# A change to a kernel

A Trainium2 kernel in Tile for eight cores. Each change is traced through the code before it is run; then its result is given, and at the end why.

## The inputs

From the reference program:

~~~python
D_MODEL = 1024
BATCH = 1
SEQ = 256
DEPTH = 2
HEAD_DIM = 64
ROPE_THETA = 10000.0
NORM_EPS = 1e-6
Q_BLOCK = 128
NEG_INF = -1e30
NSA_Q_HEADS = 8
NSA_KV_HEADS = 2
NSA_GROUP = NSA_Q_HEADS // NSA_KV_HEADS
N_BRANCH = 3
CMP_LEN = 32
CMP_STRIDE = 16
CMP_HIDDEN = 256
SLC_LEN = 64
SLC_TOPN = 16
WIN_LEN = 512
FORCE_BONUS = 1e4
DIL_PAIRS = ((128, 1), (512, 4), (2048, 16))
DIL_N_GROUPS = len(DIL_PAIRS)
DIL_HEADS_PER_GROUP = 4
DIL_SLOT_HEADS = DIL_N_GROUPS * DIL_HEADS_PER_GROUP
DIL_MAX_WINDOW = max(w for w, _ in DIL_PAIRS)
SB_HEADS = D_MODEL // HEAD_DIM
D_FF = 2816
CONV_WIDTH = 3
NSA_Q_COLS = NSA_Q_HEADS * HEAD_DIM
NSA_KV_COLS = 2 * N_BRANCH * NSA_KV_HEADS * HEAD_DIM
NSA_GATE_COLS = NSA_Q_HEADS * N_BRANCH
DIL_COLS = 3 * DIL_SLOT_HEADS * HEAD_DIM
EVEN_IN = NSA_Q_COLS + NSA_KV_COLS + NSA_GATE_COLS + DIL_COLS
EVEN_OUT = NSA_Q_HEADS * HEAD_DIM + DIL_HEADS_PER_GROUP * HEAD_DIM
ODD_IN = 3 * SB_HEADS * HEAD_DIM
ODD_OUT = SB_HEADS * HEAD_DIM
def setup_float32(seed: int = 0) -> dict:
    key = jax.random.key(0)
    ks = jax.random.split(key, 13)
    n_even = (DEPTH + 1) // 2
    n_odd = DEPTH // 2
    f32 = jnp.float32
    def w(k, shape, fan_in):
        return jax.random.normal(k, shape, f32) * fan_in ** -0.5
    return {
        'x': jax.random.normal(ks[0], (BATCH, SEQ, D_MODEL), f32),
        'norm_g': 1.0 + 0.05 * jax.random.normal(ks[1], (DEPTH, 4, D_MODEL), f32),
        'even_w_in': w(ks[2], (n_even, D_MODEL, EVEN_IN), D_MODEL),
        'even_w_out': w(ks[3], (n_even, EVEN_OUT, D_MODEL), EVEN_OUT),
        'cmp_pe': 0.02 * jax.random.normal(ks[4], (n_even, 2, CMP_LEN, HEAD_DIM), f32),
        'cmp_w1': w(ks[5], (n_even, 2, CMP_LEN * HEAD_DIM, CMP_HIDDEN), CMP_LEN * HEAD_DIM),
        'cmp_w2': w(ks[6], (n_even, 2, CMP_HIDDEN, HEAD_DIM), CMP_HIDDEN),
        'odd_w_in': w(ks[7], (n_odd, D_MODEL, ODD_IN), D_MODEL),
        'odd_w_out': w(ks[8], (n_odd, ODD_OUT, D_MODEL), ODD_OUT),
        'ffn_w_up': w(ks[9], (DEPTH, D_MODEL, 2 * D_FF), D_MODEL),
        'ffn_conv_w': w(ks[10], (DEPTH, CONV_WIDTH, 2 * D_FF), CONV_WIDTH),
        'ffn_conv_b': 0.02 * jax.random.normal(ks[11], (DEPTH, 2 * D_FF), f32),
        'ffn_w_down': w(ks[12], (DEPTH, D_FF, D_MODEL), D_FF),
    }
def setup_float32(seed=0):
    import zlib
    import numpy as np
    out = dict(_drawn_inputs(seed))
    spreads = {}
    factors = {}
    for name, (base, spread) in spreads.items():
        noise = np.random.default_rng([zlib.crc32(name.encode()), seed]).standard_normal(out[name].shape)
        drawn = base * np.exp(spread * noise) if base else spread * noise
        out[name] = jnp.asarray(drawn.astype(out[name].dtype))
    for name, factor in factors.items():
        out[name] = (out[name] * factor).astype(out[name].dtype)
    return out
def setup_inputs():
    return {k: jnp.asarray(v).astype(jnp.bfloat16) for k, v in setup_float32(0).items()}
~~~

## The kernel

This version passes the check below.

~~~python
import numpy as np
import ml_dtypes
from concourse import mybir
import concourse.bass as bass
F32 = mybir.dt.float32
BF = mybir.dt.bfloat16
AF = mybir.ActivationFunctionType
OP = mybir.AluOpType
AX = mybir.AxisListType
GROUPS = [list(range(8))]
EPS = 1e-6
NEG = -1e30
UP_T = ((0, 128), (128, 128), (256, 96))
SHARED = dict(send=4, junk=1, dgf=2, xcs=3, dg=8, cvt=6, ge=2, glu=2, P3=2, hg2=2, yg=2, ygg=1, u=1, v=1, r2=2, hs=4,
              t=1, h=2, y2=1, hx=1, M=1, m2=1)
def input_shard_spec():
    return {"ffn_w_down": (None, ("core_a", "core_b", "hbm"), None), "cmp_w1": (None, None, None, "hbm")}
def _tables():
    inv = np.power(10000.0, -np.arange(32, dtype=np.float64) / 32)
    d = np.arange(128) % 32
    def cs(pos):
        ang = np.float32(pos)[None, :] * np.float32(inv)[:, None]
        return np.cos(ang)[d], np.sin(ang)[d]
    nat = {}
    rot = np.zeros((128, 128))
    for b in (0, 64):
        for i in range(32):
            rot[b + i + 32, b + i] = -1
            rot[b + i, b + i + 32] = 1
    nat["rot"] = rot
    c, s = cs(np.arange(16) * 16 + 31)
    nat["ccos"], nat["csin"] = c, s
    i = np.arange(128)
    n = np.arange(16)
    for ti in range(2):
        nat["mcmp%d" % ti] = np.where((n[None, :] * 16 + 31 > i[:, None] + 128 * ti) | (n[None, :] == 15), NEG, 0)
    nat["val"] = np.stack([(i >= 31) * 1.0, np.ones(128)], 1)
    dij = i[:, None] - i[None, :]
    c, s = cs(np.arange(256))
    tabs, m0 = [], []
    for p in range(8):
        A = np.zeros((2, 128, 256))
        for b, rope in ((0, p in (0, 1, 4, 5)), (64, p < 4)):
            A[0, b:b + 64] = c[:64] if rope else 1.0
            A[1, b:b + 64] = s[:64] if rope else 0.0
        f = 0.125 if p < 3 else 1.0
        B = np.stack([c * f if p < 5 else c * 0 + 1, s * f if p < 5 else s * 0])
        tabs.append(np.concatenate([A, B]).transpose(1, 0, 2))
    nat["m12"] = np.concatenate([np.where((dij >= 0) & (dij % q == 0), 0, NEG) for q in (2, 8)], 1)
    nat["qcs"] = np.concatenate([c, s], 1) * 0.125
    for hf in range(2):
        dlt = (2 * i + hf)[:, None] - np.arange(256)[None, :]
        m0.append(np.where((dlt >= 0) & (dlt <= 128), 0, NEG))
    return nat, np.stack(tabs), np.stack(m0)
def _pack(d):
    off, pos, arrs = {}, 0, []
    for k, v in d.items():
        w = v.shape[1]
        wp = (w + 15) // 16 * 16
        a = np.zeros((128, wp), np.float32)
        a[:, :w] = v
        arrs.append(a)
        off[k] = (pos, w)
        pos += wp
    return np.concatenate(arrs, 1), off
def kernel(tc, ins, outs):
    nc = tc.nc
    pid = nc.partition_id()
    grp = pid // 4
    kind = (pid // 2) % 2
    half = pid % 2
    slot = pid // 2
    nat, tabs, m0 = _tables()
    natb, noff = _pack(nat)
    bfn = ml_dtypes.bfloat16
    nat_d = nc.inline_tensor(natb.astype(bfn), name="cnat")
    tab_d = nc.inline_tensor(tabs.astype(bfn), name="ctab")
    m0_d = nc.inline_tensor(m0.astype(bfn), name="cm0")
    NW = natb.shape[1]
    with tc.sbuf_pool(name="w", bufs=1) as wp, tc.sbuf_pool(name="a", bufs=1) as ap, \
         tc.psum_pool(name="ps", bufs=8) as pp:
        cnt = [0]
        def sb(shape, dt=BF, name=None):
            if name in SHARED:
                return ap.tile(shape, dt, name=name, tag=name, bufs=SHARED[name])
            cnt[0] += 1
            return ap.tile(shape, dt, name="%s_%d" % (name or "t", cnt[0]))
        def ps(shape, dt=F32):
            return pp.tile(shape, dt, name="ps", tag="ps")
        def wt(shape, name, dt=BF):
            return wp.tile(shape, dt, name=name)
        def gate_on(t, ev):
            if ev is not None:
                nc.gpsimd.tensor_copy(t, ev)
        def inst(r):
            return getattr(r, "ins", r)
        LE = "natural_log_exp_and_others"
        nc.scalar.preload_act_table_set(LE)
        kvr = wt([64, 8, 2, 256], "kvr")
        dr = wt([64, 8, 128], "dr")
        crecv = wt([64, 8, 16], "crecv")
        orecvs = [wt([128, 8, 32], "orecv%d" % i) for i in range(2)]
        hTs = [wt([128, 2, 256], "hT%d" % i) for i in range(12)]
        frecvs = [wt([128, 8, 64], "frecv%d" % i) for i in range(8)]
        fr = wt([32, 2, 8, 512], "fr")
        land = [kvr, dr, crecv, fr] + orecvs + hTs + frecvs
        opened = tc.collective(replica_groups=GROUPS, shared_outs=[l[:] for l in land], sems=len(land) + 1)
        cc = opened.__enter__()
        sent = [0]
        order = tc.manual_schedule()
        order.__enter__()
        def const(name, v, shape=(128, 128), dt=BF):
            t = wt(list(shape), name, dt)
            nc.gpsimd.memset(t[:], v)
            return t
        def select(name, v, step, op, fill):
            t = const(name, v)
            nc.gpsimd.affine_select(out=t[:], in_=t[:], pattern=[[step, 128]], compare_op=op, fill=fill, base=0,
                                    channel_multiplier=-step)
            return t[:]
        wz = wt([128, 256], "wz")
        nc.vector.memset(wz[:], 0.0)
        epsc = wt([128, 1], "epsc", F32)
        nc.vector.memset(epsc[:], EPS)
        ident = select("ident", 1.0, -1, OP.is_equal, 0.0)
        onef = const("onef", 1.0, dt=F32)
        sel = const("sel", 1.0, (64, 2, 224))
        nc.gpsimd.affine_select(out=sel[:], in_=sel[:], pattern=[[-1, 2], [-2, 224]], compare_op=OP.is_equal, fill=0.0, base=192,
                                channel_multiplier=1)
        mcau = select("mcau", 0.0, -1, OP.is_ge, NEG)
        x = ins["x"]
        win = ins["even_w_in"][0].rearrange("(c p) n -> p c n", p=128)
        xr = [wt([128, 1024], "xr%d" % t) for t in range(2)]
        gr = wt([64, 128], "gr")
        nc.sync.dma_start(out=xr[0][:], in_=x[0, 0:128, :])
        nc.sync.dma_start(out=gr[:], in_=ins["norm_g"].rearrange("l k (c p) -> (l k c) p", p=128))
        nc.sync.dma_start(out=xr[1][:], in_=x[0, 128:256, :])
        wA = wt([128, 8, 128], "wA")
        nc.sync.dma_start(out=wA[:, :, 0:64], in_=win[:, :, bass.ds(768 + pid * 64, 64)])
        nc.sync.dma_start(out=wA[:, :, 64:128], in_=win[:, :, bass.ds(2072 + (pid // 4) * 768 + (pid % 4) * 64, 64)])
        cn = wt([128, NW], "cn")
        n0 = noff["m12"][0]
        nc.sync.dma_start(out=cn[:, 0:n0], in_=nat_d[:, 0:n0])
        tab = wt([128, 4, 256], "tab")
        nc.sync.dma_start(out=tab[:], in_=tab_d.rearrange("q p m n -> p q (m n)")[:, bass.ds(pid, 1), :])
        wB = wt([128, 8, 256], "wB")
        blk = ((pid % 7) * 27 + 5) // 20
        for q in range(2):
            nc.sync.dma_start(out=wB[:, q * 4:q * 4 + 4], in_=win[:, q * 4:q * 4 + 4, bass.ds(1304 + blk * 256, 256)])
        wD = wt([128, 8, 128], "wD")
        nc.sync.dma_start(out=wD[:, :, 0:64], in_=win[:, :, bass.ds(512 + kind * 128 + grp * 64, 64)])
        per = wt([32, 64], "per")
        nc.sync.dma_start(out=per[:], in_=ins["cmp_pe"][0].rearrange("k l d -> l k d")[:, bass.ds(kind, 1), :])
        nc.sync.dma_start(out=wD[:, :, 64:128], in_=win[:, :, bass.ds(pid * 64, 64)])
        n1 = noff["qcs"][0]
        nc.sync.dma_start(out=cn[:, n1:], in_=nat_d[:, n1:])
        w1 = wt([128, 8, 2, 128], "w1")
        nc.sync.dma_start(out=w1[:].rearrange("p s e h -> p s (e h)"),
                          in_=ins["cmp_w1"][0].rearrange("k (s p e) h -> p k s (e h)", p=128, e=2)[:, bass.ds(kind, 1)])
        w2 = wt([128, 64], "w2")
        nc.sync.dma_start(out=w2[:], in_=ins["cmp_w2"][0].rearrange("k (hh p) d -> p k hh d", p=128)[:, bass.ds(kind, 1), bass.ds(half, 1), :])
        wg = wt([128, 8, 3], "wg")
        md0 = wt([128, 256], "md0")
        def load_late(ev):
            gate_on(md0[0:1, 0:1], ev)
            gate_on(cn[0:1, n0:n0 + 1], ev)
            gate_on(wg[0:1, 0, 0:1], ev)
            nc.sync.dma_start(out=md0[:], in_=m0_d.rearrange("q p n -> p q n")[:, bass.ds(half, 1), :])
            nc.sync.dma_start(out=cn[:, n0:n1], in_=nat_d[:, n0:n1])
            nc.sync.dma_start(out=wg[:], in_=win[:, :, bass.ds(1280 + pid * 3, 3)])
        wo0 = wp.tile([128, 6, 1024], BF, name="wo0", tag="wo", bufs=1)
        we = ins["even_w_out"][0]
        def load_out0(qs, ev):
            for q in qs:
                gate_on(wo0[0:1, q * 2, 0:1], ev)
            for q in qs:
                nc.sync.dma_start(out=wo0[:, q * 2:q * 2 + 2], in_=we[q * 256:q * 256 + 256].rearrange("(r p) n -> p r n", p=128))
        xh = wt([32, 1024], "xh")
        cvr = wt([16, 352], "cvr")
        cwv = ins["ffn_conv_w"].rearrange("l t (g n) -> (l t g) n", g=2)
        wu = [[wt([128, 8, 352], "wu%d%d" % (l, g)) for g in range(2)] for l in range(2)]
        wdn = [wt([128, 3, 1024], "wdn%d" % l) for l in range(2)]
        wi1 = [wt([128, 8, 128], "wi1%d" % k) for k in range(3)]
        def load_small():
            nc.sync.dma_start(out=xh[:], in_=x[0][bass.ds(pid * 32, 32), :])
            nc.sync.dma_start(out=cvr[0:12], in_=cwv[:, bass.ds(pid * 352, 352)])
            nc.sync.dma_start(out=cvr[12:16], in_=ins["ffn_conv_b"].rearrange("l (g n) -> (l g) n", g=2)[:, bass.ds(pid * 352, 352)])
        def load_up(l, gs, ev):
            up = ins["ffn_w_up"][l].rearrange("(c p) (g n) -> p c g n", p=128, g=2)
            for q in gs:
                for g in range(2):
                    gate_on(wu[l][g][0:1, q * 4, 0:1], ev)
                    nc.sync.dma_start(out=wu[l][g][:, q * 4:q * 4 + 4], in_=up[:, q * 4:q * 4 + 4, g, bass.ds(pid * 352, 352)])
        def load_down(l, ev):
            dn = ins["ffn_w_down"][l]
            gate_on(wdn[l][0:1, 0, 0:1], ev)
            nc.sync.dma_start(out=wdn[l][:, 0:2], in_=dn[0:256].rearrange("(m p) n -> p m n", p=128))
            gate_on(wdn[l][0:1, 2, 0:1], ev)
            nc.sync.dma_start(out=wdn[l][0:96, 2], in_=dn[256:352])
        def load_odd_in(ks, ev):
            for k in ks:
                for q in range(2):
                    gate_on(wi1[k][0:1, q * 4, 0:1], ev)
                    nc.sync.dma_start(out=wi1[k][:, q * 4:q * 4 + 4], in_=ins["odd_w_in"][0].rearrange("(c p) n -> p c n", p=128)[:, q * 4:q * 4 + 4, bass.ds(k * 1024 + pid * 128, 128)])
        def load_odd_out(ev):
            wo1 = wp.tile([128, 8, 1024], BF, name="wo1", tag="wo", bufs=1)
            for q in range(4):
                gate_on(wo1[0:1, q * 2, 0:1], ev)
                nc.sync.dma_start(out=wo1[:, q * 2:q * 2 + 2], in_=ins["odd_w_out"][0][q * 256:q * 256 + 256].rearrange("(r p) n -> p r n", p=128))
            return wo1
        def C(k, p0=0, p1=128):
            o, w = noff[k]
            return cn[p0:p1, o:o + w]
        def table(after, name):
            if name == "gelu":
                nc.scalar.preload_act_table(AF.Gelu_apprx_tanh)
            elif name == "rsqrt":
                nc.scalar.preload_act_table(AF.Abs_reciprocal_sqrt)
            elif name == "softplus":
                nc.scalar.preload_act_table(AF.Softplus)
            else:
                nc.scalar.preload_act_table_set(LE)
        def bcast(dst, src, **kw):
            r = cc.sems[sent[0]]
            sent[0] += 1
            inc = cc.remote_dma_broadcast_einops(dst, src, remote_sem=r, **kw)
            cc.wait_inc(r, inc, acquire=[dst])
        def dummies(n):
            if not n:
                return
            d = ps([128, 256])
            for _ in range(n):
                nc.tensor.matmul(d[:], wz[:, 0:128], wz[:], start=True, stop=True)
        dummies(10)
        gT = wp.tile([128, 64], F32, name="gT")
        xT = wp.tile([128, 8, 256], BF, name="xT")
        rsn = wp.tile([128, 2], F32, name="rsn")
        nrs = wp.tile([128, 2], F32, name="nrs")
        ss = sb([128, 2], F32, "ss")
        def G(l, k):
            return gT[:, (l * 4 + k) * 8:(l * 4 + k) * 8 + 8]
        for t in range(2):
            for c in range(8):
                if c % 4 == 0:
                    tp = ps([128, 4, 128], BF)
                nc.tensor.transpose(tp[:, c % 4], xr[t][:, c * 128:c * 128 + 128], ident)
                if t == 0 and c == 3:
                    gp = ps([128, 64], BF)
                    nc.tensor.transpose(gp[:], gr[:], ident[0:64, 0:64])
                    nc.vector.tensor_copy(gT[:], gp[:])
                if c % 4 == 3:
                    cs = slice(c - 3, c + 1)
                    nc.vector.tensor_tensor(xT[:, cs, t * 128:t * 128 + 128], tp[:], G(0, 0)[:, cs].unsqueeze(2).to_broadcast([128, 4, 128]), OP.mult)
            junk = sb([128, 1024], BF, "junk")
            nc.scalar.activation(junk[:], xr[t][:], AF.Square, accum_out=ss[:, t:t + 1])
        dummies(5)
        nc.scalar.activation(ss[:], ss[:], AF.Ln, bias=epsc[:], scale=1.0 / 1024)
        nc.scalar.activation(rsn[:], ss[:], AF.Exp, scale=-0.5)
        rsb = ps([128, 256])
        for t in range(2):
            dgf = sb([128, 128], F32, "dgf")
            nc.scalar.activation(dgf[:], ident, AF.Copy, scale=rsn[:, t:t + 1])
            nc.tensor.matmul(rsb[:, t * 128:t * 128 + 128], onef[:], dgf[:], start=True, stop=True)
        rsbs = wt([128, 256], "rsbs", F32)
        nc.scalar.copy(rsbs[:], rsb[:])
        tabr = wt([128, 2, 256], "tabr")
        qcsr = wt([128, 2, 256], "qcsr")
        rs2 = rsbs[:].unsqueeze(1).to_broadcast([128, 2, 256])
        nc.gpsimd.tensor_tensor(tabr[:], tab[:, 2:4], rs2, OP.mult)
        def proj(out, w):
            for c in range(8):
                nc.tensor.matmul(out, w(c), xT[:, c], start=(c == 0), stop=(c == 7))
        def turn(p, t_, p0=0):
            xcs = sb([128, 2, 256], BF, "xcs")
            nc.vector.tensor_tensor(xcs[p0:], p[p0:].unsqueeze(1).to_broadcast([128 - p0, 2, 256]), t_, OP.mult)
            def finish():
                o = ps([128, 256])
                nc.tensor.matmul(o[p0:], ident[p0:, p0:], xcs[p0:, 0], start=True, stop=False)
                nc.tensor.matmul(o[p0:], C("rot")[p0:, p0:], xcs[p0:, 1], start=False, stop=True)
                return o
            return finish
        pA = ps([128, 256])
        proj(pA[:], lambda c: wA[:, c])
        fin = turn(pA, tab[:, 0:2])
        dsend = wt([64, 4, 2, 128], "dsend")
        pB = [ps([128, 256]) for q in range(2)]
        proj(pB[0][:], lambda c: wB[:, c, 0:128])
        oA = fin()
        kvs = wt([64, 2, 256], "kvs")
        for j in range(2):
            nc.vector.tensor_tensor(kvs[:, j], oA[j * 64:j * 64 + 64], rsbs[0:64], OP.mult)
        bcast(kvr[:], kvs[:], repeat="R p a f -> S p R a f")
        nc.gpsimd.tensor_tensor(qcsr[64:], C("qcs")[64:].rearrange("p (a t) -> p a t", a=2), rs2[64:], OP.mult)
        load_late(kvs[0:1, 0, 0:1])
        fins = [turn(pB[0], tabr[:])]
        proj(pB[1][:], lambda c: wB[:, c, 128:256])
        fins.append(turn(pB[1], tabr[:]))
        pD = ps([128, 256])
        proj(pD[:], lambda c: wD[:, c])
        for q in range(2):
            o = fins[q]()
            for j in range(2):
                nc.scalar.copy(dsend[:, q * 2 + j], o[j * 64:j * 64 + 64].rearrange("p (i q) -> p q i", q=2))
        bcast(dr[:], dsend[:].rearrange("p s h f -> p (s h) f"), rearrange="R p S f -> S p R f")
        load_out0([0, 1], dsend[0:1, 3, 0, 0:1])
        sc = wt([64, 256], "sc")
        nc.vector.tensor_tensor(sc[:], pD[0:64], rsbs[0:64], OP.mult)
        fin = turn(pD, qcsr[64:], 64)
        pe_p = ps([64, 32], BF)
        nc.tensor.transpose(pe_p[:], per[:], ident[0:32, 0:32])
        peT = wt([64, 32], "peT")
        nc.scalar.copy(peT[:], pe_p[:])
        cwp = ps([128, 2, 8, 15])
        pev = peT[:].rearrange("p (s l) -> p l s", l=4)
        sca = sc[:]
        for e in range(2):
            for l4 in range(4):
                st = sel[:, e, 96 - 32 * l4:224 - 32 * l4]
                win_ = bass.AP(sca.tensor, sca.offset + l4, [list(sca.ap[0]), [4, 8], [16, 15]])
                nc.tensor.matmul(cwp[:, e], st, win_, start=(l4 == 0), stop=False)
                nc.tensor.matmul(cwp[:, e], st, pev[:, l4].unsqueeze(2).to_broadcast([64, 8, 15]), start=False, stop=(l4 == 3))
        cw = sb([128, 2, 8, 15], BF, "cw")
        nc.scalar.copy(cw[:], cwp[:])
        oq = fin()
        qT = wt([64, 256], "qT")
        nc.scalar.copy(qT[:], oq[64:128])
        hid = ps([128, 15])
        for s in range(16):
            nc.tensor.matmul(hid[:], w1[:, s // 2, s % 2], cw[:, s % 2, s // 2], start=(s == 0), stop=(s == 15))
        gu = sb([128, 15], F32, "gu")
        nc.scalar.activation(gu[:], hid[:], AF.Square)
        nc.vector.scalar_tensor_tensor(gu[:], gu[:], 1.0 / 0.044715, hid[:], OP.add, OP.mult)
        nc.vector.tensor_scalar(gu[:], gu[:], -2.0 * 0.7978845608028654 * 0.044715, 80.0, OP.mult, OP.min)
        nc.scalar.activation(gu[:], gu[:], AF.Exp)
        nc.vector.tensor_scalar(gu[:], gu[:], 1.0, None, OP.add)
        nc.vector.reciprocal(gu[:], gu[:])
        hg = sb([128, 15], BF, "hg")
        nc.vector.tensor_tensor(hg[:], gu[:], hid[:], OP.mult)
        csend = wp.tile([64, 16], BF, name="csend")
        nc.gpsimd.memset(csend[:], 0.0)
        ocat = wp.tile([128, 256], BF, name="ocat")
        nc.gpsimd.memset(ocat[64:128], 0.0)
        def src(k, a, c0=0, c1=256):
            return kvr[:, bass.ds(k, 1), a, c0:c1].rearrange("p o f -> p (o f)")
        i64 = ident[0:64, 0:64]
        def diag(w, eng):
            dg = sb([128, 128], BF, "dg")
            eng.tensor_scalar(dg[:], ident, w, None, OP.mult)
            return dg
        S, nm, Z, P, W, PT = {}, {}, {}, {}, {}, {}
        def scores(ti):
            kk = 128 * (ti + 1)
            s_ = ps([128, 2, 256])
            tq = slice(ti * 128, ti * 128 + 128)
            for b in range(2):
                if ti:
                    nc.tensor.matmul(s_[:, b, 0:128], qT[:, tq], src(grp + 4 * b, 0, 0, 128), start=True, stop=True)
                nc.tensor.matmul(s_[:, b, kk - 128:kk], qT[:, tq], src(grp + 4 * b, 0, kk - 128, kk), start=True, stop=False)
                nc.tensor.matmul(s_[:, b, kk - 128:kk], ident, mcau, start=False, stop=True)
            S[ti] = s_
            nm[ti] = sb([128, 2], F32, "nm")
            nc.vector.tensor_reduce(nm[ti][:], s_[:, :, 0:kk], AX.X, OP.max, negate=True)
            P[ti] = sb([128, 2, kk], BF, "P")
            Z[ti] = sb([128, 2], F32, "Z")
            for b in range(2):
                nc.scalar.activation(P[ti][:, b], s_[:, b, 0:kk], AF.Exp, bias=nm[ti][:, b:b + 1], accum_out=Z[ti][:, b:b + 1])
        scores(0)
        cpart = ps([64, 15])
        nc.tensor.matmul(cpart[:], w2[:], hg[:], start=True, stop=True)
        nc.vector.tensor_copy(csend[:, 0:15], cpart[:])
        bcast(crecv[:], csend[:], repeat="R p f -> S p R f")
        load_out0([2], csend[0:1, 0:1])
        load_small()
        load_up(0, [0, 1], csend[0:1, 0:1])
        load_down(0, csend[0:1, 0:1])
        load_odd_in([0], csend[0:1, 0:1])
        scores(1)
        s_ = ps([128, 512])
        nc.tensor.matmul(s_[:, 0:256], dr[:, 0], src(slot, 1), start=True, stop=False)
        nc.tensor.matmul(s_[:, 0:256], ident, md0[:], start=False, stop=True)
        for g in range(2):
            sl = slice(256 + g * 128, 384 + g * 128)
            nc.tensor.matmul(s_[:, sl], dr[:, 1 + g], dr[:, 3 + g], start=True, stop=False)
            nc.tensor.matmul(s_[:, sl], ident, C("m12")[:, g * 128:g * 128 + 128], start=False, stop=True)
        S[2] = s_
        nm[2] = sb([128, 1], F32, "nmd")
        nc.vector.tensor_reduce(nm[2][:], s_[:], AX.X, OP.max, negate=True)
        P[2] = sb([128, 512], BF, "Pd")
        Z[2] = sb([128, 1], F32, "Zd")
        gate = wp.tile([128, 2, 3], F32, name="gate")
        nc.vector.tensor_scalar(nrs[:], rsn[:], -1.0, None, OP.mult)
        p_ = ps([128, 2, 3])
        for t in range(2):
            for c in range(8):
                nc.tensor.matmul(p_[:, t], xT[:, c, t * 128:t * 128 + 128], wg[:, c], start=(c == 0), stop=(c == 7))
        for t in range(2):
            nc.vector.tensor_scalar(gate[:, t], p_[:, t], nrs[:, t:t + 1], 80.0, OP.mult, OP.min)
        nc.scalar.activation(gate[:], gate[:], AF.Exp)
        nc.scalar.activation(P[2][:], S[2][:], AF.Exp, bias=nm[2][:], accum_out=Z[2][:])
        cg = sb([64, 4, 16], BF, "cg")
        nc.vector.tensor_copy(cg[:], crecv[:, bass.ds(grp * 4, 4), :])
        kcp = ps([64, 16])
        for s in range(2):
            nc.tensor.matmul(kcp[:], i64, cg[:, s], start=(s == 0), stop=(s == 1))
        vcp = ps([16, 64])
        for s in range(2):
            nc.tensor.matmul(vcp[:], cg[:, 2 + s], i64, start=(s == 0), stop=(s == 1))
        kx = sb([64, 2, 16], BF, "kx")
        o_ = noff["ccos"][0]
        nc.vector.tensor_tensor(kx[:], kcp[:].unsqueeze(1).to_broadcast([64, 2, 16]), cn[0:64, o_:o_ + 32].rearrange("p (a n) -> p a n", a=2), OP.mult)
        kcr = ps([64, 16])
        nc.tensor.matmul(kcr[:], i64, kx[:, 0], start=True, stop=False)
        nc.tensor.matmul(kcr[:], C("rot")[0:64, 0:64], kx[:, 1], start=False, stop=True)
        nc.vector.tensor_scalar(gate[:], gate[:], 1.0, None, OP.add)
        nc.vector.reciprocal(gate[:], gate[:])
        kcT = wp.tile([64, 16], BF, name="kcT")
        nc.vector.tensor_copy(kcT[:], kcr[:])
        vc = wp.tile([16, 64], BF, name="vc")
        nc.scalar.copy(vc[:], vcp[:])
        Sc = ps([128, 2, 16])
        nmc = sb([128, 2], F32, "nmc")
        Zc = sb([128, 2], F32, "Zc")
        Pc = sb([128, 2, 16], BF, "Pc")
        for ti in range(2):
            nc.tensor.matmul(Sc[:, ti], qT[:, ti * 128:ti * 128 + 128], kcT[:], start=True, stop=False)
            nc.tensor.matmul(Sc[:, ti], ident, C("mcmp%d" % ti), start=False, stop=True)
        nc.vector.tensor_tensor(gate[:, :, 0], gate[:, :, 0], C("val"), OP.mult)
        nc.vector.tensor_reduce(nmc[:], Sc[:, :, 0:15], AX.X, OP.max, negate=True)
        for ti in range(2):
            nc.scalar.activation(Pc[:, ti, 0:15], Sc[:, ti, 0:15], AF.Exp, bias=nmc[:, ti:ti + 1], accum_out=Zc[:, ti:ti + 1])
        table(None, "rsqrt")
        vps = ps([128, 8, 64], BF)
        for b in range(2):
            for k in range(2):
                nc.tensor.transpose(vps[:, b * 2 + k], src(grp + 2 + 4 * b, 0, k * 128, k * 128 + 128), i64)
        for k in range(2):
            nc.tensor.transpose(vps[:, 4 + k], src(slot + 4, 1, k * 128, k * 128 + 128), i64)
            nc.tensor.transpose(vps[:, 6 + k], dr[:, 5 + k], i64)
        vn = wt([128, 8, 64], "vn")
        nc.scalar.copy(vn[:], vps[:])
        def probs_T(ti, between=None):
            W[ti] = sb([128, 2], F32, "W")
            nc.vector.reciprocal(W[ti][:], Z[ti][:])
            nc.vector.tensor_tensor(W[ti][:], W[ti][:], gate[:, ti, 1:3], OP.mult)
            dgs = [diag(W[ti][:, b:b + 1], nc.vector) for b in range(2)]
            tp = ps([128, 2 * (ti + 1), 128])
            n = 0
            for b in range(2):
                for k in range(ti + 1):
                    nc.tensor.matmul(tp[:, n], P[ti][:, b, k * 128:k * 128 + 128], dgs[b][:], start=True, stop=True)
                    n += 1
            PT[ti] = sb([128, n, 128], BF, "PT")
            nc.scalar.copy(PT[ti][:], tp[:])
        probs_T(0)
        probs_T(1)
        W[2] = sb([128, 1], F32, "Wd")
        nc.vector.reciprocal(W[2][:], Z[2][:])
        dg = diag(W[2][:], nc.vector)
        tp = ps([128, 4, 128])
        for k in range(4):
            nc.tensor.matmul(tp[:, k], P[2][:, k * 128:k * 128 + 128], dg[:], start=True, stop=True)
        PT[2] = sb([128, 4, 128], BF, "PTd")
        nc.vector.tensor_copy(PT[2][:], tp[:])
        Wc = sb([128, 2], F32, "Wc")
        nc.vector.reciprocal(Wc[:], Zc[:])
        nc.vector.tensor_tensor(Wc[:], Wc[:], gate[:, :, 0], OP.mult)
        tcp = ps([16, 2, 128])
        dgc = [diag(Wc[:, ti:ti + 1], nc.vector) for ti in range(2)]
        od = ps([128, 128])
        for k in range(4):
            nc.tensor.matmul(od[64:128], vn[:, 4 + k], PT[2][:, k], start=(k == 0), stop=(k == 3))
        on = [ps([64, 128]) for ti in range(2)]
        for ti in range(2):
            n = 0
            for b in range(2):
                for k in range(ti + 1):
                    nc.tensor.matmul(on[ti][:], vn[:, b * 2 + k], PT[ti][:, n], start=(n == 0), stop=False)
                    n += 1
        for ti in range(2):
            nc.tensor.matmul(tcp[0:15, ti], Pc[:, ti, 0:15], dgc[ti][:], start=True, stop=True)
        PcT = sb([16, 2, 128], BF, "PcT")
        nc.vector.tensor_copy(PcT[0:15], tcp[0:15])
        nc.scalar.copy(ocat[64:128].rearrange("p (i q) -> p q i", q=2)[:, bass.ds(half, 1), :], od[64:128])
        for ti in range(2):
            nc.tensor.matmul(on[ti][:], vc[0:15], PcT[0:15, ti], start=False, stop=True)
        nc.vector.tensor_copy(ocat[0:64, 0:128], on[0][:])
        nc.scalar.copy(ocat[0:64, 128:256], on[1][:])
        def rb(r):
            return r.unsqueeze(1).to_broadcast([128, 8, 32])
        def gb(l, k, of=None):
            return (of or gT)[:, (l * 4 + k) * 8:(l * 4 + k) * 8 + 8].unsqueeze(2).to_broadcast([128, 8, 32])
        def out_proj(o, w, even=False, fill=0):
            orecv = orecvs.pop(0)
            bcast(orecv[:], o[:].rearrange("p (s i) -> p s i", s=8), rearrange="R p S i -> S p R i")
            fill() if callable(fill) else dummies(fill)
            got, nr = orecv, 8
            if even:
                orecv, nr = sb([128, 6, 32], BF, "oc"), 6
                nc.vector.tensor_copy(orecv[0:64, 0:4], got[0:64, 0::2])
                nc.scalar.copy(orecv[64:128, 0:4], got[0:64, 1::2])
                nc.vector.tensor_tensor(orecv[0:64, 4:6], got[64:128, 0::4], got[64:128, 1::4], OP.add)
                nc.vector.tensor_tensor(orecv[64:128, 4:6], got[64:128, 2::4], got[64:128, 3::4], OP.add)
            y = [ps([128, 4, 32]) for q in range(2)]
            for c in range(8):
                for r in range(nr):
                    nc.tensor.matmul(y[c // 4][:, c % 4], w[:, r, c * 128:c * 128 + 128], orecv[:, r], start=(r == 0), stop=(r == nr - 1))
            return y
        def rsqrt(out, m):
            return nc.scalar.activation(out, m, AF.Abs_reciprocal_sqrt, bias=epsc[:])
        R = wp.tile([128, 3, 32], F32, name="R")
        nc.gpsimd.memset(R[:, 0], 1.0)
        G2, GG, GX = [wp.tile([128, 64], F32, name=n) for n in ("G2", "GG", "GX")]
        nc.gpsimd.tensor_tensor(G2[:], gT[:], gT[:], OP.add)
        nc.gpsimd.tensor_tensor(GG[:], gT[:], gT[:], OP.mult)
        nc.gpsimd.tensor_tensor(GX[:, 0:56], gT[:, 0:56], gT[:, 8:64], OP.mult)
        def ready(h, g1, g2=None):
            if g2 is None:
                return h, None, None, None
            P = sb([128, 8, 3, 32], BF, "P3")
            nc.scalar.activation(P[:, :, 0], h[:], AF.Square)
            hx = sb([128, 8, 32], F32, "hx")
            nc.gpsimd.tensor_tensor(hx[:], h[:], gb(*g1, G2), OP.mult)
            hg2 = sb([128, 8, 32], F32, "hg2")
            nc.gpsimd.tensor_tensor(hg2[:], h[:], gb(*g2), OP.mult)
            return h, hx, hg2, P
        def residual(y, st, g1, g2=None, g3=(), fill=0, tab=None):
            h, hx, hg2, P = st
            cs = [slice(0, 4), slice(4, 8)]
            y2 = sb([128, 8, 32], BF, "y2")
            yg = sb([128, 8, 32], F32, "yg")
            if g2 is not None:
                ygg = sb([128, 8, 32], F32, "ygg")
            for q in range(2):
                nc.scalar.activation(y2[:, cs[q]], y[q][:], AF.Square)
                if g2 is not None:
                    nc.vector.tensor_tensor(P[:, cs[q], 1], y[q][:], hx[:, cs[q]], OP.mult)
                    nc.vector.tensor_tensor(P[:, cs[q], 2], y2[:, cs[q]], gb(*g1, GG)[:, cs[q]], OP.mult)
                    nc.vector.tensor_tensor(ygg[:, cs[q]], y[q][:], gb(*g1, GX)[:, cs[q]], OP.mult)
                else:
                    nc.vector.tensor_tensor(yg[:, cs[q]], y[q][:], gb(*g1)[:, cs[q]], OP.mult)
            s = ps([128, 32])
            for c in range(8):
                nc.tensor.matmul(s[:], ones, y2[:, c], start=(c == 0), stop=(c == 7))
            r = R[:, 1]
            rsqrt(r, s[:])
            if g2 is None:
                t_ = sb([128, 8, 32], F32, "t")
                hb = [sb([128, 4, 32], BF, "hs") for q in range(2)]
                for q in range(2):
                    nc.vector.tensor_tensor(t_[:, cs[q]], yg[:, cs[q]], rb(r)[:, cs[q]], OP.mult)
                    nc.vector.tensor_tensor(hb[q][:], h[:, cs[q]], t_[:, cs[q]], OP.add)
                return hb
            s2 = ps([128, 3, 32])
            for c in range(8):
                nc.tensor.matmul(s2[:], ones, P[:, c], start=(c == 0), stop=(c == 7))
            dummies(fill)
            nc.vector.tensor_tensor(R[:, 2], r, r, OP.mult)
            M = sb([128, 3, 32], F32, "M")
            nc.vector.tensor_tensor(M[:], s2[:], R[:], OP.mult)
            v = sb([128, 8, 32], F32, "v")
            nc.vector.tensor_tensor(v[:, cs[0]], ygg[:, cs[0]], rb(r)[:, cs[0]], OP.mult)
            m2 = sb([128, 32], F32, "m2")
            nc.vector.tensor_reduce(m2[:], M[:].rearrange("p k i -> p i k"), AX.X, OP.add)
            nc.vector.tensor_tensor(v[:, cs[0]], v[:, cs[0]], hg2[:, cs[0]], OP.add)
            nc.vector.tensor_tensor(v[:, cs[1]], ygg[:, cs[1]], rb(r)[:, cs[1]], OP.mult)
            r2 = sb([128, 32], F32, "r2")
            last = rsqrt(r2[:], m2[:])
            if tab:
                table(last, tab)
            hT = []
            for q in range(4):
                if q == 2:
                    nc.vector.tensor_tensor(v[:, cs[1]], v[:, cs[1]], hg2[:, cs[1]], OP.add)
                hs = sb([128, 2, 32], BF, "hs")
                nc.vector.tensor_tensor(hs[:], v[:, q * 2:q * 2 + 2], r2[:].unsqueeze(1).to_broadcast([128, 2, 32]), OP.mult)
                t_ = hTs.pop(0)
                bcast(t_[:], hs[:], repeat="R p c i -> S p c (R i)")
                hT.append(t_)
            for q in range(2):
                nc.vector.tensor_tensor(yg[:, cs[q]], y[q][:], gb(*g1)[:, cs[q]], OP.mult)
            t_ = sb([128, 8, 32], F32, "t")
            nc.vector.tensor_tensor(t_[:], yg[:], rb(r), OP.mult)
            h2 = sb([128, 8, 32], F32, "h")
            nc.vector.tensor_tensor(h2[:], h[:], t_[:], OP.add)
            return hT, ready(h2, *g3)
        def H(hT, c):
            return hT[c // 2][:, c % 2]
        def exchange_sum(kts, fill):
            yps = [ps([128, 2, 256]) for b in range(4)]
            for n, (w, act) in enumerate(kts):
                for b in range(4):
                    for j in range(2):
                        nc.tensor.matmul(yps[b][:, j], w(b * 2 + j), act, start=(n == 0 and j == 0), stop=(n == 2 and j == 1))
            y = [ps([128, 4, 32]) for q in range(2)]
            recvs = []
            for q in range(4):
                send = sb([128, 8, 2, 32], BF, "send")
                dst = send[:].rearrange("p r c i -> p c r i")
                (nc.vector.tensor_copy if q % 2 else nc.scalar.copy)(dst, yps[q][:].rearrange("p c (r i) -> p c r i", r=8))
                recv = frecvs.pop(0)
                bcast(recv[:], send[:].rearrange("p r c i -> p r (c i)"), rearrange="R p S f -> S p R f")
                recvs.append(recv)
            dummies(fill)
            for q in range(4):
                c = q % 2 * 2
                for s in range(8):
                    nc.tensor.matmul(y[q // 2][:, c:c + 2].rearrange("p c i -> p (c i)"), ident, recvs[q][:, s], start=(s == 0), stop=(s == 7))
            return y
        def ffn(l, hT, fill):
            gl = sb([128, 3, 256], BF, "glu")
            us = []
            for m, (o, sz) in enumerate(UP_T):
                us.append([ps([128, 256]) for g in range(2)])
                for q in range(4):
                    for g in range(2):
                        for c in range(q * 2, q * 2 + 2):
                            nc.tensor.matmul(us[m][g][0:sz], wu[l][g][:, c, o:o + sz], H(hT, c), start=(c == 0), stop=(c == 7))
            ts = [[sb([128, 256], F32, "cvt") for g in range(2)] for m in range(3)]
            def tap(k, g, m):
                return cv[0:UP_T[m][1], m, l * 6 + k * 2 + g:l * 6 + k * 2 + g + 1]
            def tap2(m):
                sz = UP_T[m][1]
                for g in range(2):
                    nc.scalar.activation(ts[m][g][0:sz], us[m][g][0:sz], AF.Identity, bias=cv[0:sz, m, 12 + l * 2 + g:13 + l * 2 + g], scale=tap(2, g, m))
            tap2(0)
            for m, (o, sz) in enumerate(UP_T):
                if m < 2:
                    tap2(m + 1)
                for k in (1, 0):
                    for g in range(2):
                        nc.vector.scalar_tensor_tensor(ts[m][g][0:sz, 2 - k:256], us[m][g][0:sz, 0:254 + k], tap(k, g, m), ts[m][g][0:sz, 2 - k:256], OP.mult, OP.add)
                ge = sb([128, 256], F32, "ge")
                gi_ = nc.scalar.activation(ge[0:sz], ts[m][0][0:sz], AF.Gelu_apprx_tanh)
                (nc.vector if m == 2 else nc.gpsimd).tensor_tensor(gl[0:sz, m], ge[0:sz], ts[m][1][0:sz], OP.mult)
            table(gi_, "rsqrt")
            return exchange_sum([((lambda c, m=m, sz=sz: wdn[l][0:sz, m, c * 128:c * 128 + 128]), gl[0:sz, m]) for m, (o, sz) in enumerate(UP_T)], fill)
        ones = const("ones", 1.0 / 1024)[:]
        ev = ocat[0:1, 128:129]
        cv = wp.tile([128, 3, 16], F32, name="cv")
        h = wp.tile([128, 8, 32], F32, name="h0")
        def rows():
            for m, (o, sz) in enumerate(UP_T):
                cvp = ps([128, 16], BF)
                nc.tensor.transpose(cvp[0:sz], cvr[:, o:o + sz], ident[0:16, 0:16])
                nc.scalar.copy(cv[0:sz, m], cvp[0:sz])
            hp = ps([128, 8, 32], BF)
            for c in range(8):
                nc.tensor.transpose(hp[:, c], xh[:, c * 128:c * 128 + 128], ident[0:32, 0:32])
            nc.scalar.copy(h[:], hp[:])
        y = out_proj(ocat, wo0, True, rows)
        st = ready(h, (0, 1), (0, 2))
        load_odd_in([1, 2], ev)
        hT, st = residual(y, st, (0, 1), (0, 2), ((0, 3), (1, 0)), 14, "gelu")
        ev = hT[3][0:1, 0, 0:1]
        wo1 = load_odd_out(ev)
        load_up(1, [0], ev)
        nones = const("nones", -1.0)[:]
        ntri = select("ntri", -1.0, -1, OP.is_ge, 0.0)
        smul = select("smul", 1.0, 1, OP.is_gt, 0.0)
        sneg = select("sneg", 0.0, 1, OP.is_gt, NEG)
        sq_ = [const("sq%d" % b, 0.0, (128, 256)) for b in range(2)]
        y = ffn(0, hT, 8)
        load_up(1, [1], wdn[0][0:1, 0, 0:1])
        hT, st = residual(y, st, (0, 3), (1, 0), ((1, 1), (1, 2)), 14, "softplus")
        load_down(1, hT[3][0:1, 0, 0:1])
        k = sb([128, 256], BF, "sk")
        p_ = [ps([128, 256]) for i in range(2)]
        for q in range(4):
            for i in range(2):
                for c in range(q * 2, q * 2 + 2):
                    nc.tensor.matmul(p_[i][:], wi1[i][:, c], H(hT, c), start=(c == 0), stop=(c == 7))
        nc.scalar.activation(sq_[0][0:64], p_[0][0:64], AF.Copy, scale=0.125)
        nc.vector.tensor_scalar(sq_[1][64:128], p_[0][64:128], 0.125, None, OP.mult)
        nc.vector.tensor_copy(k[:, 0:128], p_[1][:, 0:128])
        nc.scalar.copy(k[:, 128:256], p_[1][:, 128:256])
        v = sb([128, 2, 128], BF, "sv")
        Ls, As, os_ = [], [], sb([128, 256], BF, "os")
        for hd in range(2):
            z = ps([128, 384])
            L = sb([128, 384], BF, "L")
            nc.tensor.matmul(z[:, 0:256], k[:, 0:128], sq_[hd][:], start=True, stop=True)
            nc.tensor.matmul(z[:, 256:384], k[:, 128:256], sq_[hd][:, 128:256], start=True, stop=True)
            sp = nc.scalar.activation(L[:], z[:], AF.Softplus)
            Lm = L[:].rearrange("p (a t) -> p a t", a=3)[:, 0::2]
            nc.vector.tensor_tensor(Lm, Lm, smul.unsqueeze(1).to_broadcast([128, 2, 128]), OP.mult)
            Ls.append(L)
        table(sp, LE)
        pv_ = ps([128, 2, 128])
        for t in range(2):
            for c in range(8):
                nc.tensor.matmul(pv_[:, t], H(hT, c)[:, t * 128:t * 128 + 128], wi1[2][:, c], start=(c == 0), stop=(c == 7))
        nc.vector.tensor_copy(v[:], pv_[:])
        for hd in range(2):
            L = Ls[hd]
            a_ = ps([128, 384])
            nc.tensor.matmul(a_[:, 0:256], k[:, 0:128], sq_[hd][:], start=True, stop=False)
            nc.tensor.matmul(a_[:, 256:384], k[:, 128:256], sq_[hd][:, 128:256], start=False, stop=False)
            nc.tensor.matmul(a_[:, 0:128], ident, sneg, start=False, stop=False)
            nc.tensor.matmul(a_[:, 256:384], ident, sneg, start=False, stop=False)
            nc.tensor.matmul(a_[:, 0:384], ntri, L[:], start=False, stop=False)
            nc.tensor.matmul(a_[:, 128:256], nones, L[:, 256:384], start=False, stop=True)
            A = sb([128, 384], BF, "A")
            nc.scalar.activation(A[:], a_[:], AF.Exp)
            As.append(A)
        for hd in range(2):
            p0, p1 = hd * 64, hd * 64 + 64
            A = As[hd]
            o = ps([128, 256])
            nc.tensor.matmul(o[p0:p1, 0:256], v[:, 0, p0:p1], A[:, 0:256], start=True, stop=False)
            nc.tensor.matmul(o[p0:p1, 128:256], v[:, 1, p0:p1], A[:, 256:384], start=False, stop=True)
            (nc.scalar.copy if hd else nc.vector.tensor_copy)(os_[p0:p1], o[p0:p1])
        table(None, "rsqrt")
        y = out_proj(os_, wo1, False, 4)
        hT, st = residual(y, st, (1, 1), (1, 2), ((1, 3),), 14, "gelu")
        y = ffn(1, hT, 8)
        hb = residual(y, st, (1, 3))
        for q in range(2):
            fp = ps([32, 512], BF)
            for c in range(4):
                nc.tensor.transpose(fp[:, c * 128:c * 128 + 128], hb[q][:, c], ident)
            fs = sb([32, 512], BF, "fs")
            (nc.scalar.copy if q else nc.vector.tensor_copy)(fs[:], fp[:])
            bcast(fr[:, q], fs[:], repeat="R p f -> S p R f")
        for q in range(2):
            nc.sync.dma_start(out=outs[0][0].rearrange("(r p) d -> p r d", p=32)[:, :, q * 512:q * 512 + 512], in_=fr[:, q])
        order.__exit__(None, None, None)
        opened.__exit__(None, None, None)
~~~

## The check

Each version is built for the chip and then run in the instruction-level simulator with its race detector on. The run must end, and the outputs must be finite and agree with the reference within bounds. A version can fail by a data race, a semaphore race, a deadlock, NaN or inf, wrong values, a read of memory that it has not written, or a refusal by the build. The simulator fills memory that was never written with NaN and refuses most reads of bytes that still belong to an earlier tile. Tile gives a tile its slot at its first write; tiles of one tag take their slots in the order in which the code first writes them, while other ready work may be reordered; a deadlock over slots is found when the kernel is built.

## Change 1, to the kernel above

~~~diff
--- before.py
+++ after.py
@@ -102,9 +102,9 @@
         orecvs = [wt([128, 8, 32], "orecv%d" % i) for i in range(2)]
         hTs = [wt([128, 2, 256], "hT%d" % i) for i in range(12)]
         frecvs = [wt([128, 8, 64], "frecv%d" % i) for i in range(8)]
-        fr = wt([32, 2, 8, 512], "fr")
+        fr = wt([128, 8, 256], "fr")
         land = [kvr, dr, crecv, fr] + orecvs + hTs + frecvs
-        opened = tc.collective(replica_groups=GROUPS, shared_outs=[l[:] for l in land], sems=len(land) + 1)
+        opened = tc.collective(replica_groups=GROUPS, shared_outs=[l[:] for l in land], sems=len(land) + 3)
         cc = opened.__enter__()
         sent = [0]
         order = tc.manual_schedule()
@@ -523,33 +523,21 @@
             hg2 = sb([128, 8, 32], F32, "hg2")
             nc.gpsimd.tensor_tensor(hg2[:], h[:], gb(*g2), OP.mult)
             return h, hx, hg2, P
-        def residual(y, st, g1, g2=None, g3=(), fill=0, tab=None):
+        def residual(y, st, g1, g2, g3, fill=0, tab=None, load=None):
             h, hx, hg2, P = st
             cs = [slice(0, 4), slice(4, 8)]
             y2 = sb([128, 8, 32], BF, "y2")
-            yg = sb([128, 8, 32], F32, "yg")
-            if g2 is not None:
-                ygg = sb([128, 8, 32], F32, "ygg")
+            ygg = sb([128, 8, 32], F32, "ygg")
             for q in range(2):
                 nc.scalar.activation(y2[:, cs[q]], y[q][:], AF.Square)
-                if g2 is not None:
-                    nc.vector.tensor_tensor(P[:, cs[q], 1], y[q][:], hx[:, cs[q]], OP.mult)
-                    nc.vector.tensor_tensor(P[:, cs[q], 2], y2[:, cs[q]], gb(*g1, GG)[:, cs[q]], OP.mult)
-                    nc.vector.tensor_tensor(ygg[:, cs[q]], y[q][:], gb(*g1, GX)[:, cs[q]], OP.mult)
-                else:
-                    nc.vector.tensor_tensor(yg[:, cs[q]], y[q][:], gb(*g1)[:, cs[q]], OP.mult)
+                nc.vector.tensor_tensor(P[:, cs[q], 1], y[q][:], hx[:, cs[q]], OP.mult)
+                nc.vector.tensor_tensor(P[:, cs[q], 2], y2[:, cs[q]], gb(*g1, GG)[:, cs[q]], OP.mult)
+                nc.vector.tensor_tensor(ygg[:, cs[q]], y[q][:], gb(*g1, GX)[:, cs[q]], OP.mult)
             s = ps([128, 32])
             for c in range(8):
                 nc.tensor.matmul(s[:], ones, y2[:, c], start=(c == 0), stop=(c == 7))
             r = R[:, 1]
             rsqrt(r, s[:])
-            if g2 is None:
-                t_ = sb([128, 8, 32], F32, "t")
-                hb = [sb([128, 4, 32], BF, "hs") for q in range(2)]
-                for q in range(2):
-                    nc.vector.tensor_tensor(t_[:, cs[q]], yg[:, cs[q]], rb(r)[:, cs[q]], OP.mult)
-                    nc.vector.tensor_tensor(hb[q][:], h[:, cs[q]], t_[:, cs[q]], OP.add)
-                return hb
             s2 = ps([128, 3, 32])
             for c in range(8):
                 nc.tensor.matmul(s2[:], ones, P[:, c], start=(c == 0), stop=(c == 7))
@@ -576,6 +564,9 @@
                 t_ = hTs.pop(0)
                 bcast(t_[:], hs[:], repeat="R p c i -> S p c (R i)")
                 hT.append(t_)
+            if load:
+                load(hs[0:1, 0, 0:1])
+            yg = sb([128, 8, 32], F32, "yg")
             for q in range(2):
                 nc.vector.tensor_tensor(yg[:, cs[q]], y[q][:], gb(*g1)[:, cs[q]], OP.mult)
             t_ = sb([128, 8, 32], F32, "t")
@@ -600,7 +591,7 @@
                 recv = frecvs.pop(0)
                 bcast(recv[:], send[:].rearrange("p r c i -> p r (c i)"), rearrange="R p S f -> S p R f")
                 recvs.append(recv)
-            dummies(fill)
+            fill() if callable(fill) else dummies(fill)
             for q in range(4):
                 c = q % 2 * 2
                 for s in range(8):
@@ -648,12 +639,13 @@
                 nc.tensor.transpose(hp[:, c], xh[:, c * 128:c * 128 + 128], ident[0:32, 0:32])
             nc.scalar.copy(h[:], hp[:])
         y = out_proj(ocat, wo0, True, rows)
+        load_odd_in([1, 2], ev)
         st = ready(h, (0, 1), (0, 2))
-        load_odd_in([1, 2], ev)
-        hT, st = residual(y, st, (0, 1), (0, 2), ((0, 3), (1, 0)), 14, "gelu")
-        ev = hT[3][0:1, 0, 0:1]
-        wo1 = load_odd_out(ev)
-        load_up(1, [0], ev)
+        wo1 = []
+        def loads0(ev):
+            wo1.append(load_odd_out(ev))
+            load_up(1, [0], ev)
+        hT, st = residual(y, st, (0, 1), (0, 2), ((0, 3), (1, 0)), 14, "gelu", loads0)
         nones = const("nones", -1.0)[:]
         ntri = select("ntri", -1.0, -1, OP.is_ge, 0.0)
         smul = select("smul", 1.0, 1, OP.is_gt, 0.0)
@@ -661,8 +653,7 @@
         sq_ = [const("sq%d" % b, 0.0, (128, 256)) for b in range(2)]
         y = ffn(0, hT, 8)
         load_up(1, [1], wdn[0][0:1, 0, 0:1])
-        hT, st = residual(y, st, (0, 3), (1, 0), ((1, 1), (1, 2)), 14, "softplus")
-        load_down(1, hT[3][0:1, 0, 0:1])
+        hT, st = residual(y, st, (0, 3), (1, 0), ((1, 1), (1, 2)), 14, "softplus", lambda ev: load_down(1, ev))
         k = sb([128, 256], BF, "sk")
         p_ = [ps([128, 256]) for i in range(2)]
         for q in range(4):
@@ -710,18 +701,40 @@
             nc.tensor.matmul(o[p0:p1, 128:256], v[:, 1, p0:p1], A[:, 256:384], start=False, stop=True)
             (nc.scalar.copy if hd else nc.vector.tensor_copy)(os_[p0:p1], o[p0:p1])
         table(None, "rsqrt")
-        y = out_proj(os_, wo1, False, 4)
+        y = out_proj(os_, wo1[0], False, 4)
         hT, st = residual(y, st, (1, 1), (1, 2), ((1, 3),), 14, "gelu")
-        y = ffn(1, hT, 8)
-        hb = residual(y, st, (1, 3))
+        identf = wp.tile([128, 128], F32, name="identf")
+        nc.gpsimd.tensor_copy(identf[:], ident)
+        hn = wp.tile([128, 256], F32, name="hn")
+        def rows_of(out, t_, i):
+            for c in range(8):
+                p = c // 2 * 32
+                nc.tensor.matmul(out[p:p + 32, c % 2 * 128:c % 2 * 128 + 128], t_[:, c], i, start=True, stop=True)
+        def last_rows():
+            hp = ps([128, 256])
+            rows_of(hp, st[0], identf[:])
+            nc.scalar.copy(hn[:], hp[:])
+        y = ffn(1, hT, last_rows)
+        y2 = sb([128, 8, 32], BF, "y2")
+        yg = sb([128, 8, 32], BF, "ygb")
         for q in range(2):
-            fp = ps([32, 512], BF)
-            for c in range(4):
-                nc.tensor.transpose(fp[:, c * 128:c * 128 + 128], hb[q][:, c], ident)
-            fs = sb([32, 512], BF, "fs")
-            (nc.scalar.copy if q else nc.vector.tensor_copy)(fs[:], fp[:])
-            bcast(fr[:, q], fs[:], repeat="R p f -> S p R f")
-        for q in range(2):
-            nc.sync.dma_start(out=outs[0][0].rearrange("(r p) d -> p r d", p=32)[:, :, q * 512:q * 512 + 512], in_=fr[:, q])
+            cs = slice(q * 4, q * 4 + 4)
+            nc.scalar.activation(y2[:, cs], y[q][:], AF.Square)
+            nc.vector.tensor_tensor(yg[:, cs], y[q][:], gb(1, 3)[:, cs], OP.mult)
+        m_ = ps([128, 1])
+        for c in range(8):
+            nc.tensor.matmul(m_[:], y2[:, c].unsqueeze(1).to_broadcast([128, 4, 32]), ones[:, 0:1], start=(c == 0), stop=(c == 7))
+        rn = sb([128, 1], F32, "rn")
+        rsqrt(rn[:], m_[:])
+        yn = ps([128, 256])
+        rows_of(yn, yg, ident)
+        fs = sb([128, 256], BF, "fs")
+        nc.vector.scalar_tensor_tensor(fs[:], yn[:], rn[:], hn[:], OP.mult, OP.add)
+        for q in range(4):
+            p = slice(q * 32, q * 32 + 32)
+            bcast(fr[p], fs[p], repeat="R p f -> S p R f")
+        for q in range(4):
+            p = slice(q * 32, q * 32 + 32)
+            nc.sync.dma_start(out=outs[0][0].rearrange("(r p) d -> p r d", p=32)[:, :, q * 256:q * 256 + 256], in_=fr[p])
         order.__exit__(None, None, None)
         opened.__exit__(None, None, None)
~~~

### Trace

**1. The hunks.**
- `fr` goes from `[32, 2, 8, 512]` to `[128, 8, 256]`, and `sems` from `len(land) + 1` to `+ 3`.
- `residual` loses its `g2 is None` branch, gains `load`, and creates `yg` (tag `yg`, 2 slots) later.
- `exchange_sum` accepts a callable `fill`.
- `load_odd_in([1, 2], ev)` moves ahead of `ready`. `wo1` becomes a list, and `loads0` and a lambda run inside `residual`, gated on `hs` instead of `hT[3]`.
- The tail is new: `identf`, `hn`, `rows_of`, `last_rows`, a per-row norm in `m_`, and four broadcasts and four output DMAs on 32-partition slices.

**2. Semaphore count.** Does `sent[0]` stay below the number of semaphores? `land` holds 4 + 2 + 12 + 8 = 26 tiles, so there are 29 semaphores. The broadcasts are kvr 1, dr 1, crecv 1, `out_proj` 2, `hTs` 3 residuals × 4 = 12, `frecvs` 2 × 4 = 8, and fr 4, which sums to 29. The last trip takes `cc.sems[28]`. Each semaphore has one broadcast and one `wait_inc`, so no wait can be met by another broadcast's increments.

**3. `hTs` consumption.** Residual calls: (0,1), (0,3), (1,1). The removed fourth call took no `hTs`. Twelve are popped, none are missing. All three remaining calls pass `g2` and `g3`, so the removed defaults are not needed.

**4. Gates on `hs`.** After the q loop `hs` is the q=3 tile, written by `nc.vector.tensor_tensor(hs[:], ...)` and read by its broadcast. `load(hs[0:1, 0, 0:1])` adds a GpSimd read of SBUF, and both readers only read. Could holding the slot jam tag `hs` (4 slots)? The next residual's four `hs` tiles wait for those reads. The gate copies themselves depend on `hs` and their destinations only, none of which depends on a later `hs`.

**5. `wo1` in the slot of `wo0`.** Tag `wo` has one slot. The first write of `wo1` is the gate copy `gate_on(wo1[0:1, q * 2, 0:1], ev)`. It must wait for the last reader of `wo0`, the matmuls in `out_proj(ocat, wo0, True, rows)`. These precede the residual in program order, and the y they produce feeds `hs` anyway. The DMAs into `wo1` overwrite the gated element, so they follow the copy. Later GpSimd work (`ready`'s `hx`, `hg2`) sits behind these copies but nothing earlier waits on it, so no cycle appears. `wo1[0]` is filled before `out_proj(os_, wo1[0], ...)`, because `loads0` runs inside the first residual.

For `load_down(1, ev)` and `load_up(1, [0], ev)` the destinations are tiles with their own slots, and their first readers, the layer 1 matmuls, come later in the text. The moved `load_odd_in` still uses `ev = ocat[0:1, 128:129]`, written by `nc.scalar.copy(ocat[0:64, 128:256], on[1][:])`.

**6. Late `yg` in `residual`.** The removed early lines that wrote `yg` belonged only to the `g2 is None` path. In the remaining path `yg` is written by the two `nc.vector.tensor_tensor(yg[:, cs[q]], y[q][:], ...)` before `t_` reads it. Every byte is written: q=0 gives columns 0–3 and q=1 gives 4–7.

**7. `last_rows`.** `st[0]` is looked up when the function is called, inside `ffn(1, ...)`. `st` is then the result of `ready(h2, (1, 3))`, that is `(h, None, None, None)`, so `st[0]` is the fp32 tile `h2`. `identf` is fp32, copied on GpSimd from SBUF `ident`. Both operands have one dtype.

For c=0: `p=0`, out `[0:32, 0:128]`. c=1: `[0:32, 128:256]`. c=4: `p=64`. c=7: `[96:128, 128:256]`. Each product is `h[:, c].T @ I`, 32 tokens by 128 features. The skill's TensorE page allows outputs starting at partitions 0, 32, 64 and 96, which become the column tile.

Does `start=True` at c=1 spoil c=0? By the skill's PSUM page, `first_mm` clears bits over the bank and quadrant, not data, and nothing later accumulates onto c=0. The data survive. All eight use K=128, so they are not different row tiles writing one bank.

**8. PSUM slots around the fill.** Tag `ps` has 8 slots. At the fill the four `yps` tiles may still be live until their copies; `us` tiles are released by the taps. `hp` is written first, then the two `y` tiles of `exchange_sum`: seven at most. `hp` is freed by `nc.scalar.copy(hn[:], hp[:])`, which needs no later instruction. The tail then adds `m_` and `yn` with two `y` live.

**9. Row norm.** `y2[:, c].unsqueeze(1).to_broadcast([128, 4, 32])` is the stationary operand: 128 columns with a zero step over the group of four. Column j·32+i holds token i. The moving operand is `ones[:, 0:1]`, N=1, bf16 like `y2`. The result is `m_[j*32+i] = sum over c and partitions of y2 / 1024`, exactly the former `s`, one copy per quadrant. This is an accumulation of eight into one column, `start` only at c=0, no interleaved group in that tile. Is a zero-step stationary legal? Dim 0 still steps one partition row, and the page's column step range for fast weight load, −1,023 to 1,024, includes 0. How the builder treats a three-dimensional stationary is not printed, which leaves a small risk.

**10. Final combination.** `rsqrt(rn[:], m_[:])` gives `[128, 1]` with bias `epsc`; the rsqrt table was loaded by `table(gi_, "rsqrt")`, and `Copy`, `Square` are fillers in every set. `yn` receives `yg` (bf16 tile `ygb`, own tag) through bf16 `ident`. `scalar_tensor_tensor(fs, yn, rn, hn, mult, add)` has one PSUM tensor and one SBUF tensor, so the limit of one PSUM tensor input holds. The value is y·g·r + h. The extra bf16 rounding of y·g is about 0.4% at worst of that term, of the order of the bf16 output and of roundings already used; `h` stays fp32. `hn` starts at partition 0, as does `yn`.

**11. Tail engines.** Scalar `Square` and vector product both read bank `y[q]`; Tile tracks same-bank pairs of two engines and serializes them. `y2` tag (1 slot) is reused after the third residual's matmuls have read it.

**12. Output layout.** `fs[q*32+i, f]` is token i, feature q·256+f, since c//2 = q. `fr[p]` is `[32, 8, 256]`, sender index in the middle. The output view slice is `[32, 8, 256]` at `q*256`. q=0 covers features 0–255, q=3 covers 768–1023: all 1024. Could a peer's broadcast for q=1 meet this core's DMA of q=0? They touch partitions 32–63 and 0–31, disjoint. Each slice is acquired by its own `wait_inc` before its DMA.

**13. Space.** `fr` falls from 16 KiB to 4 KiB per partition, while the additions come to under 3 KiB.

**14. Weighing.** No fault was followed to a failure. The riskiest new access is the zero-step three-dimensional stationary in `m_`, closed by its 128 columns and bf16 moving column; next are the partition-sliced remote writes into `fr`, closed by one semaphore per slice from `len(land) + 3`. The forecast is a pass, with a remainder for a builder check on that operand.

Verdict before the run: it passes the check (chance of passing: 83 in 100).

### Result

The version was refused by the build.

~~~text
AssertionError: matmul: the stationary operand (lhsT) lowers to [[256, 128], [0, 4], [1, 32]], which must be a [K, M] pattern with exactly one free dimension (got 3 dims including the partition dim); slice or rearrange lhsT so its free dims merge (the compiler back end: "RHS AP can only have one free dimension")
~~~

## Trying a fix

The build refuses a matmul whose stationary operand lowers to [[256, 128], [0, 4], [1, 32]]. The 256 is the partition row of `y2`, eight blocks of 32. [0, 4] and [1, 32] come from `y2[:, c].unsqueeze(1).to_broadcast([128, 4, 32])`, which the change added in the matmuls into `m_`. A zero step before a unit step cannot merge, so two free dimensions remain where one is allowed. Step 9 left open whether the builder would accept this; the fast weight load step range does not settle it. A repair must still put each token's sum in all four 32-partition groups, since `rn` scales four blocks of `yn`. Writing each group separately from the plain 32-column `y2[:, c]` does that without another tile. The other printed stationary operands have one free dimension.

~~~diff
--- before.py
+++ after.py
@@ -723,6 +723,7 @@
             nc.vector.tensor_tensor(yg[:, cs], y[q][:], gb(1, 3)[:, cs], OP.mult)
         m_ = ps([128, 1])
-        for c in range(8):
-            nc.tensor.matmul(m_[:], y2[:, c].unsqueeze(1).to_broadcast([128, 4, 32]), ones[:, 0:1], start=(c == 0), stop=(c == 7))
+        for j in range(4):
+            for c in range(8):
+                nc.tensor.matmul(m_[j * 32:j * 32 + 32], y2[:, c], ones[:, 0:1], start=(c == 0), stop=(c == 7))
         rn = sb([128, 1], F32, "rn")
         rsqrt(rn[:], m_[:])
~~~

Each stationary operand is now [128, 32] with one free dimension, and the output is [32, 1] at partition 0, 32, 64 or 96. The four sums run one after another in different quadrants, so no `start` clears another sum. The eight matmuls become 32, with no tile or PSUM slot added. `rows_of` already uses these output starts. What could still be hidden is a refusal of the broadcasts on partition slices of `fr` and `fs`, which the build had not yet reached. Chance of passing: 85 in 100.

The patched version passed the check.

The pass confirms that the second free dimension of the stationary operand was the whole obstacle, and that the partition-sliced broadcasts of `fr` and `fs`, which the forecast kept open, build and run. The patched version was not run on a chip. The patch cures the fault and keeps everything the change set out to do except the single matmul per `c`. It adds no ordering beyond queue order, and the code shows no other operand to mend.

## Why change 1 failed

The rule comes from the assertion: the stationary operand must be a `[K, M]` pattern with exactly one free dimension once its dimensions are merged. Two free dimensions of more than one element each merge only where the outer step equals the inner count times the inner step; a repeat has an outer step of 0.

Before the change the norm used `ones` as the stationary operand and `y2[:, c]` as the moving one, so nothing repeated stood on the stationary side.

On a chip. The build refuses this version, so no program exists and nothing reaches a chip.

The trace in hindsight. Step 9 visited the right line and asked "Is a zero-step stationary legal?". It answered with the column step range for fast weight load, but that range says when a fast mode engages, not how many free dimensions a weight operand may have. The remark that the builder's treatment "is not printed" was then taken as a small risk, and step 14 called the operand closed "by its 128 columns and bf16 moving column". Neither fact bears on the number of free dimensions.

The printed kernel gave a hint: its repeated matmul operands, such as `pev[:, l4].unsqueeze(2).to_broadcast([64, 8, 15])`, stand on the moving side, while its stationary operands are slices with one free dimension. That is a hint, not the rule.

The count of step 2 holds on recount, 26 landing tiles and 29 broadcasts, and the patched version showed no second fault.

To carry over. When a change broadcasts or reshapes a matmul's stationary operand, write out its lowered pattern and require one free dimension after merging; a zero-step repeat in front of a contiguous run does not merge.
